# A change to a kernel

A Trainium2 kernel in Tile. Each change is traced through the code before it is run; then its result is given, and at the end why.

## The inputs

From the reference program:

~~~python
D_MODEL = 2048
BATCH = 1
SEQ = 128
DEPTH = 1
DEC_BATCH = 1
DEC_SEQ = 256
PAST_LEN = 128
GRID_W = 64
N_HEADS_A = 16
HEAD_DIM_A = 64
WIDTH_A = N_HEADS_A * HEAD_DIM_A
NA_ROWS = 8
NA_COLS = 16
N_GROUPS_B = 8
GROUP_DIM_B = 128
WIDTH_B = N_GROUPS_B * GROUP_DIM_B
CHUNK = 128
MIX_WIDTH = WIDTH_A + WIDTH_B
IN_WIDTH = 3 * WIDTH_A + 2 * WIDTH_B
D_FF = 5632
N_MOD = 9
EPS = 1e-6
Q_BLOCK = 128
NEG_INF = -1e30
kernel_name = "hybrid_natten_gmlp_macaron_prefix_dit"
_first_inputs = setup_inputs
_narrow_inputs = setup_inputs
~~~

The reference program's inputs, by name, type and shape:

~~~text
x_prompt: float32 [1, 128, 2048]
x_sample: float32 [1, 256, 2048]
cache_k: float32 [1, 1, 128, 16, 64]
cache_v: float32 [1, 1, 128, 16, 64]
c: float32 [1, 2048]
c_ctx: float32 [2048]
w_ada: float32 [1, 2048, 18432]
b_ada: float32 [1, 18432]
ffn1_norm: float32 [1, 2048]
ffn1_w_gate: float32 [1, 2048, 5632]
ffn1_w_up: float32 [1, 2048, 5632]
ffn1_w_down: float32 [1, 5632, 2048]
mix_norm: float32 [1, 2048]
w_in: float32 [1, 2048, 5120]
rpb: float32 [1, 16, 15, 31]
gmlp_norm: float32 [1, 1024]
w_s: float32 [1, 8, 128, 128]
b_s: float32 [1, 8, 128]
out_norm_a: float32 [1, 1024]
out_norm_b: float32 [1, 1024]
w_out: float32 [1, 2048, 2048]
ffn2_norm: float32 [1, 2048]
ffn2_w_gate: float32 [1, 2048, 5632]
ffn2_w_up: float32 [1, 2048, 5632]
ffn2_w_down: float32 [1, 5632, 2048]
final_norm: float32 [2048]
~~~

## The kernel

This version passes the check below. Parts that the changes do not touch are left out, as marked.

~~~python
from collections import deque
from contextlib import ExitStack
import concourse.bass as bass
import concourse.tile as tile
from concourse import mybir
from concourse.masks import make_identity
F32 = mybir.dt.float32
F32R = mybir.dt.float32r
BF16 = mybir.dt.bfloat16
AF = mybir.ActivationFunctionType
ALU = mybir.AluOpType
AX = mybir.AxisListType
P = 128
D = 2048
KT = D // P
T = 384
TC = 128
FF = 5632
NFF = FF // P
NMOD = 9
HD = 64
CW = 512
CK = 4
NRAW = 3
NWP = 4
NADA = 2
EPS = 1e-6
GRID_W = 64
WIN = 16
NEG = -1e30
QUARTERS = (6, 6, 6, 4)
G0 = QUARTERS[0]
SEGS = ((0, TC), (TC, T))
TS = T + 2
BLOCKS = ((0, 2), (2, 4), (4, 6), (6, 8), (8, 12), (12, 16))
NPE = 0
ADA_UNITS = tuple(((0, k0, k1), (1, k0, k1)) for k0, k1 in BLOCKS) + ((tuple((2, k, k + 4) for k in range(0, NPE, 4)),) if NPE else ())
ADA_AFTER = (1,) * (28 + NPE)
NSEL = 4
KSL = (0, 0, 0, 6)
SPILL = (10, 14, 20, 26)
LATE = 6
SP0 = 46
ACTD = 2
NREST = 15
SP = (4, 228, 15, 4)
C_BADA = 0
C_G1 = C_BADA + NMOD * KT
C_GM = C_G1 + KT
C_G2 = C_GM + KT
C_GF = C_G2 + KT
C_NA = C_GF + KT
C_NB = C_NA + 8
C_NG = C_NB + 8
C_MASK = C_NG + 8
C_SEL = C_MASK + GRID_W
NPAR = C_SEL + NSEL
MIX_ORDER = (("qk", 0), ("v", 0), ("qk", 1), ("v", 1), ("qk", 2), ("qk", 3),
             ("vg", 0), ("u", 0), ("vg", 1), ("u", 1))
def stage_halves(st):
    k0, k1 = BLOCKS[st]
    pairs = [(g, k) for g in range(G0) for k in range(k0, k1)]
    return [pairs[i:i + 2] for i in range(0, len(pairs), 2)]
def plan():
    kinds, pieces = [], []
    wh = 0
    def take_a():
        pieces.append((len(kinds), None))
        kinds.append("A")
    def take_w():
        nonlocal wh
        if wh % 2 == 0:
            kinds.append("W")
            take_w.chunk = len(kinds) - 1
        pieces.append((take_w.chunk, wh % 2))
        wh += 1
# ... lines 77 to 93 left out
class Kernel:
    def __init__(self, ctx, tc, a):
        self.ctx, self.tc, self.nc, self.a = ctx, tc, tc.nc, a
    def setup(self):
        tc, nc, ctx, a = self.tc, self.nc, self.ctx, self.a
        self.main = ctx.enter_context(tc.tile_pool(name="main", bufs=1))
        self.rot = ctx.enter_context(tc.tile_pool(name="rot", bufs=2))
        self.wp = ctx.enter_context(tc.tile_pool(name="wp", bufs=NWP))
        self.acc = ctx.enter_context(tc.tile_pool(name="acc", bufs=5, space=bass.MemoryType.PSUM))
        self.mp = ctx.enter_context(tc.tile_pool(name="mp", bufs=3, space=bass.MemoryType.PSUM))
        self.dram = ctx.enter_context(tc.tile_pool(name="spill", bufs=1, space=bass.MemoryType.DRAM))
        self.par = self.tile1([P, NPAR], "par")
        self.ones = self.tile1([P, P], "ones")
        nc.vector.memset(self.ones, 1.0 / 1024.0)
# ... lines 108 to 115 left out
        self.x = [xall[:, k, :] for k in range(KT)]
        self.hh = self.tile1([P, KT, TS], "hh", F32R)
        self.hl = self.tile1([P, KT, TS], "hl", F32R)
        self.m = [self.tile1([P, KT, 2], f"m{j}") for j in range(NMOD)]
        self.s = self.tile1([P, KT, 2], "s")
        self.kinds, self.pieces = plan()
        self.order = {k: [i for i, x in enumerate(self.kinds) if x == k] for k in "WA"}
        self.issued = {"W": 0, "A": 0}
        self.freed = {"W": 0, "A": 0}
        self.next_split = 0
        self.pos = 0
        self.slot = 0
        self.at = {}
        self.late = True
        self.wide = False
        self.defer = deque()
        self.room = 2
        self.raw = {}
        self.split = {}
        self.bg = deque()
        self.lag = None
    def later(self, slot, fn):
        self.at.setdefault(max(slot, self.slot), []).append(fn)
    def tile1(self, shape, name, dt=F32):
        return self.main.tile(shape, dt, tag=name, name=name)
    def tmp(self, tag, shape=(P, T), pool=None, bufs=None):
        pool = pool or self.rot
        return pool.tile(list(shape), F32, tag=tag, name=tag, bufs=bufs)
    def bank(self, u=0):
        if u == 3 and self.wide:
            return self.misc()
        return self.acc.tile([P, CW], F32, tag="acc", name="acc")
    def misc(self):
        return self.mp.tile([P, CW], F32, tag="mp", name="mp")
    def pump(self):
        nc = self.nc
        room = {"W": self.room, "A": NADA}
        while True:
            can = [self.order[k][n] for k, n in self.issued.items()
                   if n < min(len(self.order[k]), self.freed[k] + room[k])]
            if not can:
                return
            c = min(can)
            k = self.kinds[c]
            if k == "A":
                raw = self.start.tile([P, CK * CW], F32, tag="rawa", name="rawa", bufs=NADA)
                src = self.a["wada_s"][self.issued[k]]
            else:
                raw = self.wp.tile([P, CK * CW], F32, tag="raw", name="raw", bufs=NRAW)
                src = self.a["ws"][self.issued[k]]
            (nc.gpsimd if k == "A" and self.issued[k] >= 6 else nc.sync).dma_start(out=raw, in_=src)
            self.raw[c] = raw
            self.issued[k] += 1
    def first_loads(self):
        nc = self.nc
        na = 2 * BLOCKS[0][1]
        xin = lambda k, n: nc.sync.dma_start(out=self.xall[:, k:k + n, :], in_=self.a["xT"][:, k:k + n, :])
        cols = CK * CW
        order = self.order["A"][:na - 1] + [self.order["W"][0], self.order["A"][na - 1]]
        for c in order:
            k = self.kinds[c]
            i = self.issued[k]
            if k == "A" and i < NADA:
                raw = self.start.tile([P, cols], F32, tag="rawa", name="rawa", bufs=NADA)
            else:
                raw = self.wp.tile([P, cols], F32, tag="raw", name="raw", bufs=NRAW)
            self.raw[c] = raw
            self.issued[k] += 1
            src = self.a["wada_s" if k == "A" else "ws"][i]
            if k == "W":
                w_raw, w_src = raw, src
                nc.sync.dma_start(out=raw[:, 0:1024], in_=src[:, 0:1024])
            elif i < na - 1:
                nc.sync.dma_start(out=raw, in_=src)
                if i == 1:
                    nc.sync.dma_start(out=self.par, in_=self.a["par"])
                    xin(0, 2)
            else:
                for c0 in range(0, cols, 512):
                    nc.sync.dma_start(out=raw[:, c0:c0 + 512], in_=src[:, c0:c0 + 512])
                nc.sync.dma_start(out=w_raw[:, 1024:cols], in_=w_src[:, 1024:cols])
                self.lent = set(self.order["A"][NADA:na])
        self.freed["A"] = na - NADA
        self.freed["W"] = NADA - na
    def ahead(self, n=NWP):
        nc = self.nc
        while len(self.split) < n and self.next_split < len(self.pieces):
            c, half = self.pieces[self.next_split]
            if half is not None:
                if c not in self.raw:
                    break
                src = self.raw[c][:, half * 1024:(half + 1) * 1024]
                hi = self.wp.tile([P, 1024], F32R, tag="whi", name="whi")
                lo = self.wp.tile([P, 1024], F32R, tag="wlo", name="wlo")
                nc.scalar.copy(hi, src)
                nc.vector.tensor_sub(lo, src, hi.bitcast(F32))
                self.split[self.next_split] = (hi, lo)
                if half == 1:
                    self.done(c)
            self.next_split += 1
    def done(self, c):
        del self.raw[c]
        self.freed["W" if c in self.lent else self.kinds[c]] += 1
        self.pump()
    def half(self):
        if not self.late or self.pos not in self.split:
            self.ahead()
        self.lagged()
        c, half = self.pieces[self.pos]
        assert half is not None
        parts = self.split.pop(self.pos)
        self.pos += 1
        for fn in self.at.pop(self.slot, ()):
            fn()
        self.slot += 1
        if self.bg:
            self.bg.popleft()()
        return parts
    def three(self, bank, wh, wl, xh, xl, first, last, n):
        nc = self.nc
        o, xh, xl = bank[:, :n], xh[:, :n], xl[:, :n]
        nc.tensor.matmul(o, lhsT=wl, rhs=xh, start=first, stop=False)
        nc.tensor.matmul(o, lhsT=wh, rhs=xl, start=False, stop=False)
        nc.tensor.matmul(o, lhsT=wh, rhs=xh, start=False, stop=last)
    def prod_w(self, banks, xs, kts, first, last, after=None, n=T):
        hi, lo = self.half()
        for u in range(4):
            for kk, kt in enumerate(kts):
                w0 = kk * CW + u * P
                self.three(banks[u], hi[:, w0:w0 + P], lo[:, w0:w0 + P], *xs(kt),
                           first and kk == 0, last and kk == 1, n)
            if last and after is not None:
                after(u)
    def prod_x(self, banks, xs, kts, first, last, after=None):
        nc = self.nc
        hi, lo = self.half()
# ... lines 252 to 262 left out
    def h_of(self, kt):
        return self.hh[:, kt, :], self.hl[:, kt, :]
    def ada_rows(self):
        nc = self.nc
        ct = self.tmp("ct", (P, KT, 2), bufs=1)
        nc.sync.dma_start(out=ct, in_=self.a["cT"])
        self.csil = self.start.tile([P, KT, 30 + NSEL], F32, tag="csil", name="csil", bufs=1)
        nc.vector.memset(self.csil, 0.0)
        nc.scalar.activation(self.csil[:, :, NSEL - 2:NSEL], ct, AF.Silu)
    def ada_chunk(self):
# ... lines 273 to 280 left out
        cols = nk * P
# ... lines 282 to 284 left out
        raw = self.raw[c]
# ... lines 286 to 296 left out
        sb = self.start.tile([P, CW], F32, tag="adasb", name="adasb", bufs=1)
# ... lines 298 to 301 left out
    def ada_unit(self, sb, unit, nk):
# ... lines 303 to 310 left out
        for part, (j, k0, k1) in enumerate(unit):
# ... lines 312 to 314 left out
        if j == 1:
# ... lines 316 to 319 left out
            else:
                self.shift_cols(k0, k1)
                self.make_raw(*range(k0, k1))
    def settle(self):
        while self.defer:
            self.defer.popleft()()
    def scales(self, j, cg, k0=0, k1=KT):
        nc = self.nc
        g = self.par[:, cg + k0:cg + k1]
        nc.vector.scalar_tensor_tensor(
            out=self.s[:, k0:k1, :], in0=self.m[j + 1][:, k0:k1, :], scalar=1.0,
            in1=g.rearrange("p (a b) -> p a b", b=1).to_broadcast([P, k1 - k0, 2]),
            op0=ALU.add, op1=ALU.mult)
        self.shift = self.m[j]
    def csb_load(self, kh, slot):
        nc = self.nc
        def load():
            self.csb = self.ada.tile([P, 2, 1024], F32, tag="csb", name="csb", bufs=1)
            src = self.a["crow"]
            nc.gpsimd.dma_start(out=self.csb, in_=bass.AP(tensor=src.tensor, offset=src.offset + kh * 1024,
                                                        ap=[[0, P], [D, 2], [1, 1024]]))
        def act():
            nc.scalar.activation(self.csb, self.csb, AF.Silu)
        self.later(slot, load)
        self.later(slot + ACTD, act)
    def ada_queue(self, seq, more=False):
        self.aq = list(seq)
        self.aq_dma = self.aq_done = 0
        self.aw = {}
        if not more:
            self.seen = {}
    def ada_pump(self):
        while self.aq_dma < min(self.aq_done + 3, len(self.aq)):
            j, kt, kh = self.aq[self.aq_dma]
            t = self.ada.tile([P, 1024], F32, tag="adaw", name="adaw", bufs=3)
            self.nc.gpsimd.dma_start(out=t, in_=self.a["wada_t"][j - 2, kt, kh])
            self.aw[self.aq_dma] = t
            self.aq_dma += 1
    def ada_tile(self):
        nc = self.nc
        if self.aq_done >= len(self.aq):
            return
        self.ada_pump()
        j, kt, kh = self.aq[self.aq_done]
        t = self.aw.pop(self.aq_done)
        for v in range(2):
            acc = self.m[j][:, kt, v:v + 1]
            init = acc if (j, kt) in self.seen else self.par[:, C_BADA + j * KT + kt:C_BADA + j * KT + kt + 1]
            scr = self.ada.tile([P, 1024], BF16, tag="scr", name="scr", bufs=1)
            nc.vector.tensor_tensor_reduce(out=scr, in0=t, in1=self.csb[:, v, :], scale=1.0, scalar=init,
# ... lines 370 to 372 left out
    def half_gate(self, j):
        self.nc.vector.tensor_scalar_mul(self.m[j], self.m[j], 0.5)
    def square(self, src):
        sq = self.tmp("sq", (P, TS))[:, :T]
        self.nc.scalar.square(sq, src)
        return sq
    def square_in(self, ssq, src, first):
        if first:
            self.nc.scalar.square(ssq, src)
        else:
            sq = self.square(src)
            self.nc.vector.tensor_add(ssq, ssq, sq)
    def grown(self, kt, ssq, raw, settle=True):
        if raw:
            self.raw_hi(kt)
# ... lines 388 to 390 left out
        def rest():
            if raw:
                self.raw_lo(kt)
            if kt:
                self.nc.vector.tensor_add(ssq, ssq, sq)
# ... lines 396 to 398 left out
    def rstd(self, sums, width):
        b = self.misc()
        self.nc.tensor.matmul(b[:, :T], lhsT=self.ones, rhs=sums, start=True, stop=True)
        return self.root(b, width)
    def root(self, b, width):
        nc = self.nc
        f = 1024.0 / width
        y, v, t, rs = self.tmp("sq", (P, TS))[:, :T], self.tmp("sq", (P, TS))[:, :T], self.tmp("t"), self.tmp("rs")
        nc.scalar.activation(y, b[:, :T], AF.Abs_reciprocal_sqrt, bias=self.eps, scale=f)
        nc.scalar.activation(v, b[:, :T], AF.Identity, bias=self.half_eps, scale=-0.5 * f)
        nc.vector.tensor_mul(t, y, y)
        nc.vector.tensor_mul(t, t, v)
        nc.vector.scalar_tensor_tensor(out=rs, in0=t, scalar=1.5, in1=y, op0=ALU.add, op1=ALU.mult)
        return rs
    def shift_cols(self, k0=0, k1=KT):
        nc = self.nc
        nc.scalar.copy(self.hh[:, k0:k1, T:TS], self.shift[:, k0:k1, :])
        nc.vector.tensor_sub(self.hl[:, k0:k1, T:TS], self.shift[:, k0:k1, :],
                             self.hh.bitcast(F32)[:, k0:k1, T:TS])
    def raw_hi(self, kt):
        nc = self.nc
        for v, (a, b) in enumerate(SEGS):
            nc.scalar.activation(self.hh[:, kt, a:b], self.x[kt][:, a:b], AF.Copy, scale=self.s[:, kt, v:v + 1])
    def raw_lo(self, kt):
        nc = self.nc
        for v, (a, b) in enumerate(SEGS):
            nc.vector.scalar_tensor_tensor(out=self.hl[:, kt, a:b], in0=self.x[kt][:, a:b],
                                           scalar=self.s[:, kt, v:v + 1], in1=self.hh.bitcast(F32)[:, kt, a:b],
                                           op0=ALU.mult, op1=ALU.subtract)
    def make_raw(self, *kts):
        for kt in kts:
            self.raw_hi(kt)
        for kt in kts:
            self.raw_lo(kt)
    def make_h(self, rs, *kts):
        for k in range(0, len(kts), 2):
            self.make_h_parts(self.make_h_norm(rs, *kts[k:k + 2]))
    def make_h_norm(self, rs, *kts):
        nc = self.nc
        pair = [(kt, self.tmp("t")) for kt in kts]
        for kt, t in pair:
            for v, (a, b) in enumerate(SEGS):
                nc.vector.scalar_tensor_tensor(out=t[:, a:b], in0=self.x[kt][:, a:b],
                                               scalar=self.s[:, kt, v:v + 1], in1=rs[:, a:b],
                                               op0=ALU.mult, op1=ALU.mult)
        return pair
    def make_h_parts(self, pair):
        nc = self.nc
        hf = self.hh.bitcast(F32)
        for kt, t in pair:
            for v, (a, b) in enumerate(SEGS):
                nc.scalar.activation(self.hh[:, kt, a:b], t[:, a:b], AF.Identity,
                                     bias=self.shift[:, kt, v:v + 1])
        for kt, t in pair:
            for v, (a, b) in enumerate(SEGS):
                nc.vector.scalar_tensor_tensor(out=self.hl[:, kt, a:b], in0=t[:, a:b],
                                               scalar=self.shift[:, kt, v:v + 1], in1=hf[:, kt, a:b],
                                               op0=ALU.add, op1=ALU.subtract)
    def make_h_later(self, rs, *kts):
        pair = self.make_h_norm(rs, *kts)
        self.later(self.slot + 1, lambda: self.make_h_parts(pair))
    def raw_out(self, src, rs):
        nc = self.nc
        t = self.tmp("t")
        nc.vector.tensor_mul(t, src[:, :T], rs)
        c = self.tmp("c", (P, 2))
        nc.vector.tensor_copy(c, src[:, T:TS])
        return t, c
    def glu(self, gi, u, src, rs=None, c=None):
# ... lines 468 to 472 left out
        if u % 2 == 0:
            self.lagged()
            self.sil = self.ffn.tile([P, T], F32, tag="sil", name="sil", bufs=2)
# ... lines 476 to 491 left out
    def lagged(self):
        if self.lag is not None:
            self.lag()
            self.lag = None
    def first_group(self, ssq, after):
        banks = [self.bank(u) for u in range(4)]
        rs = None
        for hf in range(8):
            self.prod_w(banks, self.h_of, (2 * hf, 2 * hf + 1), hf == 0, hf == 7,
                        lambda u: after(u, banks[u], rs), n=TS)
            if hf == 2:
                rs = self.rstd(ssq, float(D))
            if hf >= 4:
                self.make_h(rs, 2 * hf - 8, 2 * hf - 7)
        for i in range(4):
            self.later(self.slot + i, lambda kt=8 + 2 * i: self.make_h(rs, kt, kt + 1))
    def group_gu(self, gi):
        banks = [self.bank(u) for u in range(4)]
        for hf in range(8):
            self.prod_w(banks, self.h_of, (2 * hf, 2 * hf + 1), hf == 0, hf == 7,
                        lambda u: self.glu(gi, u, banks[u][:, :T]))
    def add_x(self, kt, src, gate):
        nc = self.nc
        for v, (a, b) in enumerate(SEGS):
            nc.vector.scalar_tensor_tensor(out=self.x[kt][:, a:b], in0=src[:, a:b], scalar=gate[:, kt, v:v + 1],
                                           in1=self.x[kt][:, a:b], op0=ALU.mult, op1=ALU.add)
    def put_y(self, kt, src, first):
        if first:
            self.nc.scalar.copy(self.x[kt], src[:, :T])
        else:
            self.nc.vector.tensor_add(self.x[kt], self.x[kt], src[:, :T])
    def join(self, ng, src, gate):
        free = range(2 * ng, 2 * G0)
        tiles = {}
        def load(kt):
            f = free[kt // 2 % len(free)]
            t = self.ffn.tile([P, TS], F32, tag=("gh", "gl")[kt % 2] + str(f), name="xo")
            self.nc.sync.dma_start(out=t[:, :T], in_=src[:, kt, :])
            tiles[kt] = t
        def add(kt):
            t = tiles.pop(kt)
            for v, (a, b) in enumerate(SEGS):
                self.nc.scalar.mul(self.x[kt][:, a:b], self.x[kt][:, a:b], gate[:, kt, v:v + 1])
            self.nc.vector.tensor_add(self.x[kt], self.x[kt], t[:, :T])
            if kt + 2 * len(free) < KT:
                load(kt + 2 * len(free))
        for kt in range(2 * len(free)):
            self.later(self.slot, lambda kt=kt: load(kt))
        for kt in range(KT):
            self.later(self.slot + 8 + 3 * kt // 2, lambda kt=kt: add(kt))
    def down(self, ng, gate, ssq, raw=False, first=False, final=False):
        nc = self.nc
        nch = ng // 2
# ... lines 545 to 549 left out
            def after(u):
                kt = 4 * dg + u
                if ssq is None:
                    self.put_y(kt, banks[u], first)
                else:
                    self.add_x(kt, banks[u], gate)
                    if final and kt >= KT - 2:
                        self.last_sum(kt, ssq)
                    else:
                        self.grown(kt, ssq, raw)
# ... lines 560 to 575 left out
        self.rs = self.root(bank, float(D))
    def open_ffn(self, st):
        self.ffn = st.enter_context(self.tc.tile_pool(name="ffn", bufs=1))
    def g_tile(self, f):
        self.gh[f] = self.ffn.tile([P, TS], F32R, tag=f"gh{f}", name=f"gh{f}")
        self.gl[f] = self.ffn.tile([P, TS], F32R, tag=f"gl{f}", name=f"gl{f}")
    def g_tiles(self):
        self.gh, self.gl = {}, {}
        for f in range(2 * G0):
            self.g_tile(f)
    def first_quarter_staged(self):
# ... lines 587 to 589 left out
        def after(st, g, u, bank):
            f = 2 * g + u // 2
            src = bank[:, :TS]
            if st == 0:
                tag = ("gh", "gl")[u % 2] + str(f)
                parts[f, u % 2] = self.ffn.tile([P, TS], F32, tag=tag, name="part_" + tag)
                if u % 2:
                    nc.vector.tensor_copy(parts[f, u % 2], src)
                else:
                    nc.scalar.copy(parts[f, u % 2], src)
                return
            part = parts[f, u % 2]
            if st < last:
                nc.vector.tensor_add(part, part, src)
                if st == last - 1:
                    nc.gpsimd.tensor_tensor(out=part[:, :T], in0=part[:, :T], in1=self.rs, op=ALU.mult)
                    def shifted():
                        for v, (a, b) in enumerate(SEGS):
                            nc.scalar.activation(part[:, a:b], part[:, a:b], AF.Identity,
                                                 bias=part[:, T + v:T + v + 1])
                    self.later(self.slot + 1, shifted)
                return
            tot = self.tmp("sq", (P, TS))[:, :T]
            nc.vector.tensor_add(tot, part[:, :T], src[:, :T])
            if u % 2 == 1:
                self.g_tile(f)
            self.glu(g, u, tot)
        slot = 0
        banks = {}
        for st, (k0, k1) in enumerate(BLOCKS):
            for pairs in stage_halves(st):
                hi, lo = self.half()
                order = [(kk, u) for kk in range(2) for u in range(4)]
                if k1 - k0 > 1:
                    order.sort(key=lambda o: o[1])
                if slot == 0:
                    for kk, u in order:
                        if kk == 0:
                            banks[pairs[0][0], u] = self.bank(u)
                    for w, x, i in ((hi, self.hh, 0), (hi, self.hl, 1), (lo, self.hh, 2)):
                        for kk, u in order:
                            w0 = kk * CW + u * P
                            nc.tensor.matmul(banks[pairs[0][0], u][:, :TS], lhsT=w[:, w0:w0 + P],
                                             rhs=x[:, kk, :], start=i == 0 and kk == 0, stop=i == 2 and kk == 1)
                    for u in range(4):
                        after(st, pairs[0][0], u, banks.pop((pairs[0][0], u)))
                    order = []
                for kk, u in order:
                    g, kt = pairs[kk]
                    if kt == k0:
                        banks[g, u] = self.bank(u)
                    w0 = kk * CW + u * P
                    self.three(banks[g, u], hi[:, w0:w0 + P], lo[:, w0:w0 + P], *self.h_of(kt),
                               kt == k0, kt == k1 - 1, TS if st < last else T)
                    if kt == k1 - 1:
                        after(st, g, u, banks.pop((g, u)))
                if slot < LATE:
                    self.ahead()
                self.settle()
                for _ in range(ADA_AFTER[slot] if slot < len(ADA_AFTER) else 0):
                    self.ada_chunk()
                slot += 1
    def open_mix(self, st):
        self.mix = st.enter_context(self.tc.tile_pool(name="mix", bufs=1))
    def mt(self, tag, shape, bufs=1):
        return self.mix.tile(list(shape), F32, tag=tag, name=tag, bufs=bufs)
    def group_qk(self, i, ssq=None):
        nc = self.nc
        qt = self.mt("qT", (P, 2, T), 2)
        kt_ = self.mt("kT", (P, 2, CW), 2)
        self.qT[i], self.kT[i] = qt, kt_
        self.later(self.slot + KSL[i], lambda: nc.sync.dma_start(
            out=kt_[:, :, T:CW], in_=self.a["ckT"][:, 2 * i:2 * i + 2, :]))
        def after(u, bank, rs=None):
            if rs is None:
                if u < 2:
                    nc.scalar.mul(qt[:, u, :], bank[:, :T], HD ** -0.5)
                else:
                    nc.vector.tensor_copy(kt_[:, u - 2, 0:T], bank[:, :T])
                return
            t, c = self.raw_out(bank, rs)
            if u < 2:
                nc.vector.tensor_scalar_mul(c, c, HD ** -0.5)
            for v, (a, b) in enumerate(SEGS):
                nc.scalar.activation(qt[:, u, a:b] if u < 2 else kt_[:, u - 2, a:b], t[:, a:b], AF.Identity,
                                     bias=c[:, v:v + 1], scale=HD ** -0.5 if u < 2 else 1.0)
# ... lines 676 to 692 left out
        def after(tt):
            for e in range(2):
                nc.scalar.copy(vs[e][:, tt, :], banks[tt][:, 256 * e:256 * (e + 1)])
# ... lines 696 to 700 left out
    def att_bias(self, pair, e):
        nc = self.nc
        mask = self.par[:, C_MASK:C_MASK + GRID_W].rearrange("p (a b) -> p a b", a=1).to_broadcast([P, 8, GRID_W])
        b = self.mt("bias", (P, 2, 256), 3)
        nc.sync.dma_start(out=b, in_=self.a["bias"][2 * pair + e])
        bv = b.rearrange("p a (r k) -> p (a r) k", k=GRID_W)
        nc.gpsimd.tensor_tensor(out=bv, in0=bv, in1=mask, op=ALU.add)
        self.bias[(pair, e)] = b
# ... lines 709 to 774 left out
    def att_ct(self):
        nc = self.nc
        pt = self.mt("pTc", (P, 2, TC), 2)
        b = self.misc()
        for e in range(2):
            nc.tensor.transpose(b[:, e * TC:(e + 1) * TC], self.SC[:, e, :], self.ident)
        nc.vector.tensor_copy(pt, b[:, 0:2 * TC].rearrange("p (a b) -> p a b", a=2))
        self.PTC = pt
# ... lines 783 to 799 left out
    def queue_att(self, i):
        for pr in range(2):
            self.bg += [lambda pr=pr: self.att_c(i, pr), lambda pr=pr: self.att_s(i, pr, 0),
                        lambda pr=pr: self.att_s(i, pr, 1), self.att_ct, lambda: self.att_t(0),
                        lambda: self.att_t(1), lambda pr=pr: self.att_v(i, pr)]
# ... lines 805 to 808 left out
        st = self.mt("st", (P, 2, 12), 2)
        def after(tt):
            nc.scalar.activation(vg[:, tt, :], banks[tt], AF.Gelu_apprx_tanh)
            for g in range(4):
                sq = self.tmp("sq", (P, TS))
                seg = vg[:, tt, g * P:(g + 1) * P]
                nc.vector.tensor_tensor_reduce(out=sq[:, 0:P], in0=seg, in1=seg, scale=1.0, scalar=0.0,
                                               op0=ALU.mult, op1=ALU.add,
                                               accum_out=st[:, 0, 4 * tt + g:4 * tt + g + 1])
        for hf in range(8):
            self.prod_x(banks, self.h_of, (2 * hf, 2 * hf + 1), hf == 0, hf == 7, after)
        def norm():
            v, y, t = (self.mt(n, (P, 12), 2) for n in ("n0", "n1", "n2"))
            nc.scalar.activation(y, st[:, 0, :], AF.Abs_reciprocal_sqrt, bias=self.eps, scale=1.0 / P)
            nc.vector.tensor_scalar(out=v, in0=st[:, 0, :], scalar1=1.0 / P, scalar2=EPS, op0=ALU.mult, op1=ALU.add)
            nc.vector.tensor_mul(t, y, y)
            nc.vector.scalar_tensor_tensor(out=t, in0=v, scalar=-0.5, in1=t, op0=ALU.mult, op1=ALU.mult)
            nc.vector.scalar_tensor_tensor(out=st[:, 1, :], in0=t, scalar=1.5, in1=y, op0=ALU.add, op1=ALU.mult)
            for tt in range(3):
                for g in range(4):
                    seg = vg[:, tt, g * P:(g + 1) * P]
                    nc.vector.tensor_scalar_mul(seg, seg, st[:, 1, 4 * tt + g:4 * tt + g + 1])
        def gate(g):
            gg = 4 * j + g
            b = self.misc()
            for tt in range(3):
                nc.tensor.matmul(b[:, tt * P:(tt + 1) * P], lhsT=vg[:, tt, g * P:(g + 1) * P],
                                 rhs=self.wsT[:, gg, :], start=True, stop=True)
            bs = self.bs[:, gg, :].rearrange("p (a b) -> p a b", a=1).to_broadcast([P, 3, P])
            nc.vector.scalar_tensor_tensor(out=self.x[8 + gg].rearrange("p (a b) -> p a b", a=3),
                                           in0=b[:, :T].rearrange("p (a b) -> p a b", a=3),
                                           scalar=self.par[:, C_NG + gg:C_NG + gg + 1], in1=bs,
                                           op0=ALU.mult, op1=ALU.add)
# ... lines 842 to 849 left out
        def after(u):
            gg = 4 * j + u
            t = self.tmp("t")
            nc.scalar.activation(t, banks[u][:, :T], AF.Gelu_apprx_tanh)
            nc.vector.tensor_mul(self.x[8 + gg], self.x[8 + gg], t)
            self.settle()
            self.defer.append(lambda: self.square_in(self.ssb, self.x[8 + gg], gg == 0))
            if u == 3:
                self.settle()
# ... lines 859 to 861 left out
    def out_h(self, rs, *kts):
        nc = self.nc
        ts = [(kt, self.tmp("t"), self.par[:, C_NA + kt:C_NA + kt + 1]) for kt in kts]
        for kt, t, g in ts:
            nc.vector.tensor_mul(t, self.x[kt], rs)
        for kt, t, g in ts:
            nc.scalar.activation(self.hh[:, kt, :T], t, AF.Copy, scale=g)
        for kt, t, g in ts:
            nc.vector.scalar_tensor_tensor(out=self.hl[:, kt, :T], in0=t, scalar=g,
                                           in1=self.hh.bitcast(F32)[:, kt, :T],
                                           op0=ALU.mult, op1=ALU.subtract)
    def mixer(self, ssq):
        nc, a = self.nc, self.a
        self.qT, self.kT, self.V, self.S, self.PT, self.bias = {}, {}, {}, {}, {}, {}
# ... lines 876 to 878 left out
        src = a["bs"]
        nc.sync.dma_start(out=self.bs, in_=bass.AP(tensor=src.tensor, offset=src.offset, ap=[[0, P], [P, 8], [1, P]]))
        keep = self.dram.tile([P, KT, T], F32, tag="keep", name="keep")
        self.keep = keep
        for k, sl in zip(range(0, KT, 4), SPILL):
# ... lines 884 to 898 left out
                def late(hf):
                    if j == 0:
                        return
                    if hf == 2:
                        assert not self.bg
                        self.rsa = self.rstd(self.ssa, 1024.0)
                    if hf in (3, 4, 5, 6):
                        self.out_h(self.rsa, 2 * hf - 6, 2 * hf - 5)
                    if hf in (5, 7):
                        self.x_back(2 * hf - 10)
# ... lines 909 to 913 left out
    def x_back(self, k):
        self.nc.sync.dma_start(out=self.xall[:, k:k + 4, :], in_=self.keep[:, k:k + 4, :])
    def mixer_tail(self, hf):
        if hf == 0:
            self.rsb = self.rstd(self.ssb, 1024.0)
        elif hf < 3:
            for kt in (4 + 4 * hf, 6 + 4 * hf):
                self.out_h(self.rsb, kt, kt + 1)
            if hf == 2:
                self.x_back(8)
                self.x_back(12)
    def w_out(self, gate, ssq):
        for dg in range(4):
# ... lines 927 to 930 left out
            def after(u):
                kt = 4 * dg + u
                self.add_x(kt, banks[u], gate)
                self.grown(kt, ssq, False)
# ... lines 935 to 941 left out
            self.nc.sync.dma_start(out=self.keep[:, 4 * dg:4 * dg + 4, :], in_=self.xall[:, 4 * dg:4 * dg + 4, :])
    def spread(self, runs, first, end):
        gap = ACTD + 2
        gaps = [0 if kh is None else gap for _, kh in runs]
        slots = [sl for sl in range(first, end) if sl not in self.ends]
        width = (len(slots) - sum(gaps)) / sum(n for n, _ in runs)
        pos = 0.0
        for (n, kh), g in zip(runs, gaps):
            if kh is not None:
                self.csb_load(kh, slots[int(pos) + 1])
            pos += g
            for i in range(n):
                self.later(slots[int(pos + i * width)], self.ada_tile)
            pos += n * width
    def run(self):
# ... lines 957 to 966 left out
        for n in groups:
            first += n
            self.ends.add(first - 1)
        self.ada_n = 0
        self.units = deque(ADA_UNITS)
        with ExitStack() as st:
            self.open_ffn(st)
            st0 = ExitStack()
            self.start = st0.enter_context(self.tc.tile_pool(name="start", bufs=1))
            self.ada_rows()
            self.first_loads()
            xin = lambda k, n=4: nc.sync.dma_start(out=self.xall[:, k:k + n, :], in_=a["xT"][:, k:k + n, :])
            self.gh, self.gl = {}, {}
            for _ in range(2 * BLOCKS[0][1] - 1):
                self.ada_chunk()
            self.ahead(1)
            self.ada_chunk()
            self.settle()
            self.ahead(2)
            self.pump()
            xin(2, 2)
            self.later(8, lambda: setattr(self, "room", NRAW))
            ssq = self.tmp("ssq")
            def squares(k):
                for kt in range(k, k + 4):
                    self.square_in(ssq, self.x[kt], kt == 0)
            def norm():
                self.rs = self.rstd(ssq, float(D))
            for k, sl in ((4, 6), (8, 12), (12, 18)):
                self.later(sl, lambda k=k: xin(k))
            for k, sl in ((0, 9), (4, 12), (8, 16), (12, 22)):
                self.later(sl, lambda k=k: squares(k))
            self.later(24, norm)
            one = [(2, k) for k in range(NPE, KT)] + [(j, k) for j in (3, 4) for k in range(KT)]
            two = [(j, k) for j in (5, 6, 7) for k in range(KT)]
            nrest = NREST
            self.ada_queue([(j, k, 0) for j, k in one] + [(j, k, 1) for j, k in one + two]
                           + [(j, k, 0) for j, k in two[:-nrest]])
            def switch():
                assert not self.units
                st0.close()
                self.ada = st.enter_context(self.tc.tile_pool(name="ada", bufs=1))
                self.wide = True
            self.later(31 + NPE, switch)
            n1, n2, n3, n4 = SP
            self.spread(((n1, 0),), SP0, 58)
            self.spread(((len(one) - n1, None), (len(one + two), 1), (len(two) - nrest - n3 - n4, 0)), 58, n2)
            if n3:
                self.spread(((n3, None),), n2, 249)
            if n4:
                self.spread(((n4, None),), 249, 264)
            self.later(LATE, lambda: setattr(self, "late", False))
            self.first_quarter_staged()
            for kt in range(0, BLOCKS[-1][0], 2):
                self.later(self.slot + kt, lambda kt=kt: self.make_h_later(self.rs, kt, kt + 1))
            self.down(QUARTERS[0], self.m[2], None, first=True)
            for qi, n in enumerate(QUARTERS[1:]):
                lastq = qi == len(QUARTERS) - 2
                if lastq:
                    self.half_gate(2)
                    self.join(n, a["xT"], self.m[2])
                for g in range(n):
                    self.group_gu(g)
                if lastq:
                    self.scales(3, C_GM)
                    ssq = self.tmp("ssq")
                self.down(n, self.m[2], ssq if lastq else None, raw=lastq)
# ... lines 1034 to 1040 left out
        with ExitStack() as st:
            self.ada = st.enter_context(self.tc.tile_pool(name="ada", bufs=1))
# ... lines 1043 to 1064 left out
            for k, n in ((0, 1), (1, 1)) + tuple((k, 2) for k in range(2, KT - 2, 2)) + ((KT - 2, 1), (KT - 1, 1)):
# ... lines 1066 to 1069 left out
                nc.sync.dma_start(out=a["out_y"][:, k:k + n, :], in_=self.xall[:, k:k + n, :])
def chunks(w, cols):
    import numpy as np
    parts = np.concatenate([w[:, c] for c in cols], axis=1)
    r, n = parts.shape
    k = CK * CW // n
    return parts.reshape(r // (k * P), k, P, n).transpose(0, 2, 1, 3).reshape(r // (k * P), P, CK * CW)
def layout(i):
    import numpy as np
    f = {k: np.asarray(v) for k, v in i.items()}
    f32 = np.float32
    def cols(v, n):
        return v.reshape(n, P).T
    qi = np.arange(P) % GRID_W
    ki = np.arange(GRID_W)
# ... lines 1085 to 1087 left out
    sel = (np.arange(P)[:, None] % 32 == np.arange(NSEL)[None, :]).astype(f32)
    par = np.concatenate([
        cols(f["b_ada"][0], NMOD * KT), cols(f["ffn1_norm"][0], KT), cols(f["mix_norm"][0], KT),
        cols(f["ffn2_norm"][0], KT), cols(f["final_norm"], KT), cols(f["out_norm_a"][0], 8),
        cols(f["out_norm_b"][0], 8), cols(f["gmlp_norm"][0], 8), mask, sel], axis=1)
    x = np.concatenate([f["x_prompt"][0], f["x_sample"][0]], axis=0)
    xT = x.T.reshape(KT, P, T).transpose(1, 0, 2)
    crow = np.stack([f["c_ctx"], f["c"][0]])
    cT = crow.T.reshape(KT, P, 2).transpose(1, 0, 2)
    wa = f["w_ada"][0]
    wada_s = []
    for j, k0, k1 in (part for unit in ADA_UNITS for part in unit):
        wada_s.append(chunks(wa, [slice(j * D + k0 * P, j * D + k1 * P)]))
    wada_s = np.concatenate(wada_s)
    wada_t = wa[:, 2 * D:].T.reshape(NMOD - 2, KT, P, 2, 1024).transpose(0, 1, 3, 2, 4)
    def gu(n, gi):
        cs = []
        for ff in (2 * gi, 2 * gi + 1):
            for w in ("w_gate", "w_up"):
                cs.append(f[f"{n}_{w}"][0][:, ff * P:(ff + 1) * P])
        return chunks(np.concatenate(cs, axis=1), [slice(0, CW)])
    def ffn(n, staged):
        res = []
        g0 = 0
        wd = f[f"{n}_w_down"][0]
        for qi_, ng in enumerate(QUARTERS):
            gs = [gu(n, g0 + g) for g in range(ng)]
            blocks = []
            if qi_ == 0 and staged:
                for st in range(len(BLOCKS)):
                    bs = [gs[g][k // CK, :, k % CK * CW:(k % CK + 1) * CW]
                          for pairs in stage_halves(st) for g, k in pairs]
                    blocks += bs
            if qi_ == 0 and staged:
                res.append(np.stack([np.concatenate(blocks[i:i + 4], axis=1) for i in range(0, len(blocks), 4)]))
            else:
                res += gs
# ... lines 1125 to 1128 left out
    ws = ffn("ffn1", True)
    wi = f["w_in"][0]
    for kind, j in MIX_ORDER:
        if kind == "qk":
            ws.append(chunks(wi, [slice(256 * j, 256 * (j + 1)), slice(1024 + 256 * j, 1024 + 256 * (j + 1))]))
        else:
            c0 = {"v": 2048, "u": 3072, "vg": 4096}[kind] + CW * j
            ws.append(chunks(wi, [slice(c0, c0 + CW)]))
    for dg in range(4):
        ws.append(chunks(f["w_out"][0], [slice(dg * CW, (dg + 1) * CW)]))
    ws += ffn("ffn2", False)
    ws = np.concatenate(ws)
    rpb = f["rpb"][0]
    dc = np.clip(ki[None, :] - qi[:, None] + WIN - 1, 0, 2 * WIN - 2)
    prow = np.arange(P) // GRID_W
    bias = np.empty((16, P, 2, 4, GRID_W), f32)
    for qt in range(2):
        for kr in range(4):
            dr = kr - (2 * qt + prow) + 7
            bias[:, :, qt, kr, :] = rpb[:, dr[:, None], dc]
    bias = bias.reshape(16, P, 2, 256)
    ck = f["cache_k"][0, 0].reshape(P, 8, P).transpose(2, 1, 0)
    cv = f["cache_v"][0, 0].reshape(P, 1024)
    wsT = f["w_s"][0].transpose(2, 0, 1)
    arrs = dict(par=par, xT=xT, cT=cT, crow=crow, wada_s=wada_s, wada_t=wada_t, ws=ws, bias=bias,
                ckT=ck, cv=cv, wsT=wsT, bs=f["b_s"][0])
    return {k: np.ascontiguousarray(v) for k, v in arrs.items()}
_OUTS = {"out_y": (P, KT, T), "out_k": (P, 8, TC), "out_v": (TC, 1024)}
def kernel(**inputs):
    import numpy as _np
    import concourse.bacc as _bacc
    from concourse.bass_utils import run_bass_kernel_spmd as _run
    arrays = layout(inputs)
    nc = _bacc.Bacc("TRN2", target_bir_lowering=False, num_devices=1)
    args = {}
    for name, v in arrays.items():
        args[name] = nc.dram_tensor(name, v.shape, mybir.dt.from_np(v.dtype), kind="ExternalInput").ap()
    for name, shape in _OUTS.items():
        args[name] = nc.dram_tensor(name, shape, F32, kind="ExternalOutput").ap()
    with tile.TileContext(nc) as tc:
        with ExitStack() as ctx:
            k = Kernel(ctx, tc, args)
            with tc.manual_schedule():
                k.run()
    r = _run(nc, [arrays], core_ids=[0]).results[0]
    y = r["out_y"].transpose(2, 1, 0).reshape(T, D)
    kk = r["out_k"].transpose(2, 1, 0).reshape(1, 1, TC, 16, HD)
    vv = r["out_v"].reshape(1, 1, TC, 16, HD)
    return (_np.ascontiguousarray(y[None, :TC]), _np.ascontiguousarray(y[None, TC:]),
            _np.ascontiguousarray(kk), _np.ascontiguousarray(vv))
~~~

## The check

Each version is built for the chip and then run in the instruction-level simulator with its race detector on. The run must end, and the outputs must be finite and agree with the reference within bounds. A version can fail by a data race, a semaphore race, a deadlock, NaN or inf, wrong values, a read of memory that it has not written, or a refusal by the build. The simulator fills memory that was never written with NaN and refuses most reads of bytes that still belong to an earlier tile. Tile gives a tile its slot at its first write; tiles of one tag take their slots in the order in which the code first writes them, while other ready work may be reordered; a deadlock over slots is found when the kernel is built. The race detector takes semaphore waits and drains, with what follows from them, as order. Queue order serves between TensorE's matmuls and transposes, except in the row-tile case below; on another engine it does not order a compute instruction's write after an earlier compute instruction's read, whatever the distance. It also counts as data races, when nothing orders them, two engines on one PSUM bank and 32-partition quadrant, reads included; two matmuls from different row tiles of one tiling mode into one bank and quadrant; and two Pool instructions in which different Q7 cores both read or both write the same 16 partitions, the cores being counted from each operand's start partition. A wait on an engine's compute instruction covers its earlier compute instructions. Most reads of SBUF or PSUM bytes last written under another tensor's name are refused, padding included.

## Change 1, to the kernel above

~~~diff
--- before.py
+++ after.py
@@ -32,10 +32,11 @@
 G0 = QUARTERS[0]
 SEGS = ((0, TC), (TC, T))
 TS = T + 2
-BLOCKS = ((0, 2), (2, 4), (4, 6), (6, 8), (8, 12), (12, 16))
-NPE = 0
-ADA_UNITS = tuple(((0, k0, k1), (1, k0, k1)) for k0, k1 in BLOCKS) + ((tuple((2, k, k + 4) for k in range(0, NPE, 4)),) if NPE else ())
-ADA_AFTER = (1,) * (28 + NPE)
+BLOCKS = ((0, 2), (2, 4), (4, 8), (8, 12), (12, 16))
+UNITS = ((0, 2), (2, 4), (4, 6), (6, 8), (8, 12))
+EK = 12
+ADA_UNITS = tuple(((0, k0, k1), (1, k0, k1)) for k0, k1 in UNITS)
+ADA_AFTER = (1,) * 20
 NSEL = 4
 KSL = (0, 0, 0, 6)
 SPILL = (10, 14, 20, 26)
@@ -43,6 +44,9 @@
 SP0 = 46
 ACTD = 2
 NREST = 15
+EARLY_CSB = (8, 19)
+EARLY = (11, 12, 13, 14, 15, 16, 17, 18, 22, 23, 24, 25, 26, 28, 30, 32)
+EARLY_END = 34
 SP = (4, 228, 15, 4)
 C_BADA = 0
 C_G1 = C_BADA + NMOD * KT
@@ -122,6 +126,8 @@
         self.order = {k: [i for i, x in enumerate(self.kinds) if x == k] for k in "WA"}
         self.issued = {"W": 0, "A": 0}
         self.freed = {"W": 0, "A": 0}
+        self.free = deque(range(NRAW))
+        self.buf = {}
         self.next_split = 0
         self.pos = 0
         self.slot = 0
@@ -152,7 +158,7 @@
         room = {"W": self.room, "A": NADA}
         while True:
             can = [self.order[k][n] for k, n in self.issued.items()
-                   if n < min(len(self.order[k]), self.freed[k] + room[k])]
+                   if n < min(len(self.order[k]), self.freed[k] + room[k]) and (k == "A" or self.free)]
             if not can:
                 return
             c = min(can)
@@ -161,11 +167,15 @@
                 raw = self.start.tile([P, CK * CW], F32, tag="rawa", name="rawa", bufs=NADA)
                 src = self.a["wada_s"][self.issued[k]]
             else:
-                raw = self.wp.tile([P, CK * CW], F32, tag="raw", name="raw", bufs=NRAW)
+                raw = self.raw_buf(c)
                 src = self.a["ws"][self.issued[k]]
             (nc.gpsimd if k == "A" and self.issued[k] >= 6 else nc.sync).dma_start(out=raw, in_=src)
             self.raw[c] = raw
             self.issued[k] += 1
+    def raw_buf(self, c):
+        i = self.free.popleft()
+        self.buf[c] = i
+        return self.wp.tile([P, CK * CW], F32, tag=f"raw{i}", name="raw", bufs=1)
     def first_loads(self):
         nc = self.nc
         na = 2 * BLOCKS[0][1]
@@ -178,7 +188,7 @@
             if k == "A" and i < NADA:
                 raw = self.start.tile([P, cols], F32, tag="rawa", name="rawa", bufs=NADA)
             else:
-                raw = self.wp.tile([P, cols], F32, tag="raw", name="raw", bufs=NRAW)
+                raw = self.raw_buf(c)
             self.raw[c] = raw
             self.issued[k] += 1
             src = self.a["wada_s" if k == "A" else "ws"][i]
@@ -196,7 +206,6 @@
                 nc.sync.dma_start(out=w_raw[:, 1024:cols], in_=w_src[:, 1024:cols])
                 self.lent = set(self.order["A"][NADA:na])
         self.freed["A"] = na - NADA
-        self.freed["W"] = NADA - na
     def ahead(self, n=NWP):
         nc = self.nc
         while len(self.split) < n and self.next_split < len(self.pieces):
@@ -208,14 +217,19 @@
                 hi = self.wp.tile([P, 1024], F32R, tag="whi", name="whi")
                 lo = self.wp.tile([P, 1024], F32R, tag="wlo", name="wlo")
                 nc.scalar.copy(hi, src)
-                nc.vector.tensor_sub(lo, src, hi.bitcast(F32))
+                eng = nc.gpsimd if 8 <= self.slot < EARLY_END and self.next_split % 2 else nc.vector
+                eng.tensor_tensor(out=lo, in0=src, in1=hi.bitcast(F32), op=ALU.subtract)
                 self.split[self.next_split] = (hi, lo)
                 if half == 1:
                     self.done(c)
             self.next_split += 1
     def done(self, c):
         del self.raw[c]
-        self.freed["W" if c in self.lent else self.kinds[c]] += 1
+        k = self.kinds[c]
+        if c in self.buf:
+            self.free.append(self.buf.pop(c))
+        if c not in self.lent:
+            self.freed[k] += 1
         self.pump()
     def half(self):
         if not self.late or self.pos not in self.split:
@@ -342,6 +356,49 @@
             nc.scalar.activation(self.csb, self.csb, AF.Silu)
         self.later(slot, load)
         self.later(slot + ACTD, act)
+    def early(self):
+        nc = self.nc
+        hi, lo = (t[:, EK:KT, :].rearrange("p a b -> p (a b)") for t in (self.hh, self.hl))
+        tiles = [t.bitcast(F32)[:, 0:1024] for t in (hi, lo)]
+        scr = hi.bitcast(F32)[:, 1024:1536].bitcast(BF16)
+        seq = [(j, k, kh) for kh in range(2) for k in range(EK, KT) for j in range(2)]
+        def load(i):
+            if i < len(seq):
+                j, k, kh = seq[i]
+                nc.gpsimd.dma_start(out=tiles[i % 2], in_=self.a["wada_e"][j, k - EK, kh])
+        def vectors(kh):
+            if kh == 0:
+                self.ecsb = self.raw_buf("csb")
+                load(0)
+                load(1)
+            src = self.a["crow"]
+            nc.gpsimd.dma_start(out=self.ecsb.rearrange("p (a b) -> p a b", a=2),
+                                in_=bass.AP(tensor=src.tensor, offset=src.offset + kh * 1024,
+                                            ap=[[0, P], [D, 2], [1, 1024]]))
+        def act(q):
+            piece = self.ecsb[:, 512 * q:512 * (q + 1)]
+            nc.scalar.activation(piece, piece, AF.Silu)
+        def tile_of(i):
+            j, k, kh = seq[i]
+            for v in range(2):
+                acc = self.m[j][:, k, v:v + 1]
+                init = acc if kh else self.par[:, C_BADA + j * KT + k:C_BADA + j * KT + k + 1]
+                nc.vector.tensor_tensor_reduce(out=scr, in0=tiles[i % 2], in1=self.ecsb[:, 1024 * v:1024 * (v + 1)],
+                                               scale=1.0, scalar=init, op0=ALU.mult, op1=ALU.add, accum_out=acc)
+            load(i + 2)
+        def end():
+            self.free.append(self.buf.pop("csb"))
+            self.room = NRAW
+            self.scales(0, C_G1, EK, KT)
+            self.make_h_later(self.rs, EK, EK + 1)
+        for kh in range(2):
+            self.later(EARLY_CSB[kh], lambda kh=kh: vectors(kh))
+            for q in range(4):
+                self.later(EARLY_CSB[kh] + 1 + q // 2, lambda q=q: act(q))
+        for i, sl in enumerate(EARLY):
+            self.later(sl, lambda i=i: tile_of(i))
+        self.later(EARLY_END, end)
+        self.later(EARLY_END + 1, lambda: self.make_h(self.rs, EK + 2, EK + 3))
     def ada_queue(self, seq, more=False):
         self.aq = list(seq)
         self.aq_dma = self.aq_done = 0
@@ -634,7 +691,9 @@
                     for u in range(4):
                         after(st, pairs[0][0], u, banks.pop((pairs[0][0], u)))
                     order = []
-                for kk, u in order:
+                for at, (kk, u) in enumerate(order):
+                    if at == 4:
+                        self.settle()
                     g, kt = pairs[kk]
                     if kt == k0:
                         banks[g, u] = self.bank(u)
@@ -985,7 +1044,7 @@
             self.ahead(2)
             self.pump()
             xin(2, 2)
-            self.later(8, lambda: setattr(self, "room", NRAW))
+            self.early()
             ssq = self.tmp("ssq")
             def squares(k):
                 for kt in range(k, k + 4):
@@ -997,7 +1056,7 @@
             for k, sl in ((0, 9), (4, 12), (8, 16), (12, 22)):
                 self.later(sl, lambda k=k: squares(k))
             self.later(24, norm)
-            one = [(2, k) for k in range(NPE, KT)] + [(j, k) for j in (3, 4) for k in range(KT)]
+            one = [(2, k) for k in range(KT)] + [(j, k) for j in (3, 4) for k in range(KT)]
             two = [(j, k) for j in (5, 6, 7) for k in range(KT)]
             nrest = NREST
             self.ada_queue([(j, k, 0) for j, k in one] + [(j, k, 1) for j, k in one + two]
@@ -1007,7 +1066,7 @@
                 st0.close()
                 self.ada = st.enter_context(self.tc.tile_pool(name="ada", bufs=1))
                 self.wide = True
-            self.later(31 + NPE, switch)
+            self.later(36, switch)
             n1, n2, n3, n4 = SP
             self.spread(((n1, 0),), SP0, 58)
             self.spread(((len(one) - n1, None), (len(one + two), 1), (len(two) - nrest - n3 - n4, 0)), 58, n2)
@@ -1099,6 +1158,7 @@
     for j, k0, k1 in (part for unit in ADA_UNITS for part in unit):
         wada_s.append(chunks(wa, [slice(j * D + k0 * P, j * D + k1 * P)]))
     wada_s = np.concatenate(wada_s)
+    wada_e = wa[:, :2 * D].T.reshape(2, KT, P, 2, 1024)[:, EK:].transpose(0, 1, 3, 2, 4)
     wada_t = wa[:, 2 * D:].T.reshape(NMOD - 2, KT, P, 2, 1024).transpose(0, 1, 3, 2, 4)
     def gu(n, gi):
         cs = []
@@ -1150,7 +1210,7 @@
     ck = f["cache_k"][0, 0].reshape(P, 8, P).transpose(2, 1, 0)
     cv = f["cache_v"][0, 0].reshape(P, 1024)
     wsT = f["w_s"][0].transpose(2, 0, 1)
-    arrs = dict(par=par, xT=xT, cT=cT, crow=crow, wada_s=wada_s, wada_t=wada_t, ws=ws, bias=bias,
+    arrs = dict(par=par, xT=xT, cT=cT, crow=crow, wada_s=wada_s, wada_t=wada_t, wada_e=wada_e, ws=ws, bias=bias,
                 ckT=ck, cv=cv, wsT=wsT, bs=f["b_s"][0])
     return {k: np.ascontiguousarray(v) for k, v in arrs.items()}
 _OUTS = {"out_y": (P, KT, T), "out_k": (P, 8, TC), "out_v": (TC, 1024)}
~~~

### Trace

**Step 1. Hunks in order.**
- `BLOCKS` becomes five stages. `UNITS` stops at column tile 12 (`EK = 12`). `ADA_AFTER` falls to 20 entries.
- `EARLY_CSB`, `EARLY` and `EARLY_END` are new slot tables.
- Tag `raw` (3 buffers) becomes `raw0`..`raw2` (1 buffer each), with `self.free` and `self.buf` as bookkeeping. `pump`, `first_loads` and `done` follow.
- `ahead` sends some `lo` subtractions to GpSimd.
- `early()` is new. It uses `hh` and `hl` rows 12..15 as DMA staging and scratch, one raw buffer as `ecsb`, `m[0]` and `m[1]` columns 12..15, and tag `t` through `make_h_later` and `make_h`.
- `settle()` is added in the middle of a half.
- `room = NRAW` moves from slot 8 to `end`. `switch` moves from 31 to 36. `wada_e` is a new input.

**Step 2. Stage slots.** `stage_halves` gives 6·(k1−k0)/2 halves. The stages therefore take slots 0–5, 6–11, 12–23, 24–35 and 36–47, which is 48 as before. A two-column unit has 2+2 chunks and the four-column unit 4+4. The total is 4·4+8 = 24, which equals 4 chunks up front plus 20 from `ADA_AFTER`. The counts agree. `plan`, `ada_chunk` and `ada_unit` are partly left out, and nothing is rested on their hidden lines.

**Step 3. Is unit (6,8) in time?** Its last chunk is taken at the end of slot 11. If its work is deferred, slot 12 holds pairs (0,4),(0,5), and `if at == 4: self.settle()` runs inside slot 12. Rows 6 and 7 are first read in slot 13. Unit (8,12) ends at slot 19 and is read from slot 24. Both are early enough.

**Step 4. Raw buffers.** In `first_loads`, A2 takes 0, W0 takes 1 and A3 takes 2. `freed["A"] = 2`, `freed["W"] = 0`.
- `done(A0)` and `done(A1)` issue A4 and A5.
- `done(A2)` frees buffer 0, and W1 (1 < 0+2) takes it.
- `done(A3)` frees 2, while W with 2 < 2 does not issue.
- The second half of W0 frees 1 and sets `freed["W"] = 1`, so W2 takes 2 and buffer 1 stays free.

With `room` 2, W never holds more than two of three buffers. `self.free.popleft()` for `"csb"` at slot 8 therefore finds one. `end` returns it and raises `room` to 3. Readers of an old buffer are emitted before `done`, so a new load waits only on earlier code. This closes on `n < ... self.freed[k] + room[k]` with `and (k == "A" or self.free)`.

**Step 5. Staging in `hh` and `hl`.** Rows 12..15 hold 4·386 = 1544 words. Tile 0 is `hi` 0..1023, scratch is `hi` 1024..1535 (1024 bf16), and tile 1 is `lo` 0..1023. They are disjoint and inside the rows. Only stage 4, from slot 36, reads those rows in the matmuls, with n = T. Load i+2 overwrites tile i%2 after both reductions of tile i, an overlap that Tile orders.

**Step 6. Values.** `wada_e` reshapes to (2,4,2,128,1024), with index (j, k−12, kh). Each reduction multiplies by silu of `crow[v, kh*1024+i]`. For kh = 0 the start value is the bias column, for kh = 1 it is `acc`.
- First trip: i = 0 at slot 11 after activations at 9 and 10.
- Middle: i = 7 at slot 18, then the reload of `ecsb` at 19 and activations at 20 and 21, then i = 8 at slot 22.
- Last: i = 15 at slot 32.

`scales(0, C_G1, 12, 16)` follows at slot 34. `rs` comes at slot 24. The formula holds.

**Step 7. GpSimd subtraction.** Its operands are all in SBUF. The Trainium skill's "PSUM — Partial Sum Buffer" forbids only PSUM operands to that engine. All operands start at partition 0, so the Q7 cores keep to their own partitions. Nothing here fails on the printed lines.

**Step 8. Who holds tag `t` between slots 34 and 35?** `self.tmp("t")` uses pool `rot` with `bufs=2`. `end` at slot 34 calls `make_h_later(self.rs, 12, 13)`. `make_h_norm` writes two tiles, t1 and t2. They are read by `make_h_parts`, which is queued by `self.later(self.slot + 1, ...)`. `half` runs the functions before `self.slot += 1`, so the target is slot 35.

Question: what stands first in `at[35]`? `early()` registered `self.later(EARLY_END + 1, lambda: self.make_h(self.rs, EK + 2, EK + 3))` before slot 0. `later` appends. So `at[35]` holds `make_h(14, 15)` first, and `make_h_parts` for 12 and 13 is appended after it.

**Step 9. Run slot 35.** `for fn in self.at.pop(self.slot, ())` first runs `make_h(14, 15)`. Its VectorE writes to t3 and t4 are first writes of the third and fourth tiles of a two-buffer tag. t3 needs t1 released, and t1's release depends on all its accessors. Those include the ScalarE `Identity` activation and the VectorE `scalar_tensor_tensor` in `make_h_parts` for 12 and 13, both emitted after `make_h(14, 15)`.

On VectorE, the write of t3 stands ahead of the t1 reader. On ScalarE, the activations reading t3 and t4 stand ahead of those reading t1. In code order VectorE waits for itself: t3's write waits for a later instruction on the same queue. That is a cycle.

**Step 10. Can reordering break it?** If other ready work could be moved, the readers of t1 could go first and the cycle would dissolve. The kernel is built under `with tc.manual_schedule():`, whose name says the written order is kept. The code's own spacing fits that: the other `make_h_later` calls are at `self.slot + kt` with kt stepping by 2, so each pair's parts run before the next pair's norm. `ahead` likewise caps live splits at four before emitting. The exact rule of `manual_schedule` is not printed, so some doubt remains.

**Step 11. Remaining places.** `switch` at slot 36 closes `start` after the last chunk at slot 19. The `wide` banks follow it. The partial tiles use `self.rs` from slot 25 on, after `norm` at 24. Stage 2 keeps four `acc` banks over two halves, as the first groups of (8,12) did. These show no fault.

**Step 12. Weighing.** One fault stands out: tag `t` with two buffers is asked for tiles three and four before the readers of one and two are emitted, because the slot-35 list puts `make_h(14, 15)` first. In written order this is a certain deadlock, which the build would find. The forecast is a deadlock over slots. The rest traces clean, so a pass is likely only if the schedule moves the late readers forward.

Verdict before the run: it deadlocks (chance of passing: 24 in 100).

### Result

The version deadlocked.

~~~text
DeadlockException: Deadlock detected!
Tile t_1859 (needed by I-1861, InstTensorScalarPtr from kernel.py::498) is waiting for a slot of tag 't' (without tag= or offset=, a tile's tag is its name) of pool 'rot' (bufs=2); all of that tag's slots are held by t_1821, t_1822.
Tile raw_1927 (needed by I-1928, InstDMACopy from kernel.py::172) is waiting for a slot of tag 'raw0' of pool 'wp' (bufs=1); all of that tag's slots are held by raw_1738.
If the tiles on a line above must be live at the same time, raise bufs= for their tag or give some of them another tag.
  line 1228, in kernel: with tile.TileContext(nc) as tc:
~~~

## Trying a fix

Steps 8 and 9 found it: `t_1859` is the first tile of `make_h(14, 15)`, while `t_1821` and `t_1822` await their `make_h_parts`. `raw_1927` likely only queues behind that. Registering the second pair inside `end`, after `make_h_later`, orders slot 35 with no added buffer.

~~~diff
--- before.py
+++ after.py
@@ -392,4 +392,5 @@
             self.scales(0, C_G1, EK, KT)
             self.make_h_later(self.rs, EK, EK + 1)
+            self.later(EARLY_END + 1, lambda: self.make_h(self.rs, EK + 2, EK + 3))
         for kh in range(2):
             self.later(EARLY_CSB[kh], lambda kh=kh: vectors(kh))
@@ -399,5 +400,4 @@
             self.later(sl, lambda i=i: tile_of(i))
         self.later(EARLY_END, end)
-        self.later(EARLY_END + 1, lambda: self.make_h(self.rs, EK + 2, EK + 3))
     def ada_queue(self, seq, more=False):
         self.aq = list(seq)
~~~

`end` runs while `self.slot` is 34, so both entries land in `at[35]`, now with `make_h_parts` for 12 and 13 first. Two `t` tiles are live at a time, and all four rows are ready before slot 36. No space is added. What remains is a fault hidden until now: the `raw0` wait proving separate, or the build refusing the staging through `hh` and `hl`. Neither shows on the printed lines. Chance of passing: 77 in 100.

The patched version was refused by the build.

~~~text
DOES NOT COMPILE: [INTERNAL_ERROR] [NCC_INLA001] Unhandled exception with message: === BIR verification failed ===
Reason: Instruction output is consumed by FP32r matmult I-199 but is not rounded to FP32r
Instruction: I-629
Opcode: DMACopy
Instruction Source: (DMACopy: I-629)Source Kernel "kernel:"File "kernel.py",line 368
Output index: 0
Argument AP:
Access Pattern: [[6176,128],[1,1024]]
Offset: 4632
Memory Location: {hh_87}@SB<0,43392>(128x24704)#Internal DebugInfo: <hh_87||[128, 16, 386]>
[cut]
~~~

### A second try, on top of the first

The run shows the slot deadlock gone; a fault it hid now shows. DMA I-629 writes 1024 words into `hh_87` at offset 4632 = 12·386, row `EK`, likely as plain F32 through `t.bitcast(F32)`. Matmul I-199 consumes `hh` as FP32r, and, as the message puts it, an instruction output consumed so must be rounded to FP32r. The lines `tiles = [t.bitcast(F32)...` set it off; `hl` and the BF16 `scr` break the same rule. Rounding the weights would change values, so the staging needs its own F32 tiles. As `part_` tiles already do on `gh` tags, they can share slots with F32R tiles: one `whi` and one `wlo` slot, with at most three live splits in the window. Scratch takes tag `sq`, whose 1544 bytes hold 512 BF16 but not 1024, hence reductions in two pieces.

~~~diff
--- before.py
+++ after.py
@@ -209,4 +209,6 @@
     def ahead(self, n=NWP):
         nc = self.nc
+        if 8 <= self.slot < EARLY_END:
+            n = min(n, NWP - 1)
         while len(self.split) < n and self.next_split < len(self.pieces):
             c, half = self.pieces[self.next_split]
@@ -359,7 +361,5 @@
     def early(self):
         nc = self.nc
-        hi, lo = (t[:, EK:KT, :].rearrange("p a b -> p (a b)") for t in (self.hh, self.hl))
-        tiles = [t.bitcast(F32)[:, 0:1024] for t in (hi, lo)]
-        scr = hi.bitcast(F32)[:, 1024:1536].bitcast(BF16)
+        tiles = []
         seq = [(j, k, kh) for kh in range(2) for k in range(EK, KT) for j in range(2)]
         def load(i):
@@ -370,4 +370,6 @@
             if kh == 0:
                 self.ecsb = self.raw_buf("csb")
+                for tag in ("whi", "wlo"):
+                    tiles.append(self.wp.tile([P, 1024], F32, tag=tag, name="stage_" + tag))
                 load(0)
                 load(1)
@@ -381,9 +383,12 @@
         def tile_of(i):
             j, k, kh = seq[i]
+            scr = self.rot.tile([P, 512], BF16, tag="sq", name="escr")
             for v in range(2):
                 acc = self.m[j][:, k, v:v + 1]
-                init = acc if kh else self.par[:, C_BADA + j * KT + k:C_BADA + j * KT + k + 1]
-                nc.vector.tensor_tensor_reduce(out=scr, in0=tiles[i % 2], in1=self.ecsb[:, 1024 * v:1024 * (v + 1)],
-                                               scale=1.0, scalar=init, op0=ALU.mult, op1=ALU.add, accum_out=acc)
+                for c0 in (0, 512):
+                    init = acc if kh or c0 else self.par[:, C_BADA + j * KT + k:C_BADA + j * KT + k + 1]
+                    nc.vector.tensor_tensor_reduce(out=scr, in0=tiles[i % 2][:, c0:c0 + 512],
+                                                   in1=self.ecsb[:, 1024 * v + c0:1024 * v + c0 + 512],
+                                                   scale=1.0, scalar=init, op0=ALU.mult, op1=ALU.add, accum_out=acc)
             load(i + 2)
         def end():
~~~

Plain F32 and BF16 writes no longer reach `hh` or `hl`. At slot 8 three splits are live, so one slot of each weight tag is free; the last staging read is at slot 32 and the fourth split returns at 34. No space is added. The risks are a tag that rotates strictly instead of giving any free slot, a changed order of raw loads, and a later fault in the simulator. A pass is likelier than not. Chance of passing: 73 in 100.

The patched version passed the check.

The run confirms that both messages are gone and the outputs agree; the patched version was not run on a chip. The patch cures the deadlock and, for the check, the refusal. It gives up one live split (three, not four) in slots 8 to 33 and doubles the reductions from 32 to 64. The first try's "Neither shows on the printed lines" is false for the staging: `t.bitcast(F32)` is printed. That `raw0` was downstream is borne out.

## Why change 1 failed

In the written order, which `manual_schedule` keeps here, the deadlock follows from Tile's rule that a slot is freed only after every accessor of its tile, from the two buffers of tag `t`, and from `later` appending. The late pairs that `run` registers, before and after the change, go through `make_h_later` at slots two apart, so each pair's readers precede the next pair's writes.

The second fault has another rule, which the build's own message states: an output consumed by an FP32r matmul must be rounded to FP32r. The refusal seems to go by the tensor, not by the rows read at the time: it names matmul I-199, numbered below the DMA I-629. In the printed code the columns of rows 12 to 15 that stage 4 reads are rewritten by `make_h_parts` first, yet the staging DMA still counts as a producer of `hh`. Before the change the printed writers of `hh` and `hl` wrote them as F32R. Separate F32 tiles in the slots of `whi` and `wlo` keep the staged weights unrounded and out of tensors that matmuls consume.

On a chip. The build stops while the instructions are being ordered, so no program exists and nothing reaches a chip.

The trace in hindsight. The forecast was right, by the true cause. Steps 8 and 9 decided it: the registration order in `at[35]` and the two-buffer count of `t`. The result settles the doubt of step 10, since no reordering dissolved the cycle.

Step 12's "The rest traces clean" is false. Step 5 weighed overlap and order for the staging inside `hh` and `hl`, but not the type with which it writes tensors that FP32r matmuls consume, and the build refused that once the deadlock was gone. Steps 2 and 3 rest partly on left-out lines of `ada_chunk` and `ada_unit`, such as that one call takes one chunk, so step 2's "nothing is rested on their hidden lines" is false too. Step 10 rested on the name `manual_schedule`.

To carry over. When a change mixes callbacks registered up front with callbacks appended at run time to the same slot, list that slot's order and count the live tiles of each tag, checking that, where all slots of a tag are held, at least one of the held tiles has its last use before the next first write. When it borrows a tensor as staging, check too that each new write has the type which that tensor's matmuls require.
